# A change to a kernel

A Trainium2 kernel in raw Bass. Each change is traced through the code before it is run; then its result is given, and at the end why.

## The inputs

From the reference program:

~~~python
D_MODEL = 1024
BATCH = 1
SEQ = 256
DEPTH = 2
DEC_BATCH = 8
DEC_SEQ = 4
PAST_LEN = 2048
PAGE_SIZE = 128
N_A_LAYERS = DEPTH // 2
N_B_LAYERS = DEPTH - N_A_LAYERS
N_DENSE = (DEPTH + 1) // 2
N_MOE = DEPTH // 2
CONV_WIDTH = 31
N_HEADS = 16
HEAD_DIM = 64
N_KV_HEADS = 4
GROUP = N_HEADS // N_KV_HEADS
BLOCK = 64
TOP_N = 16
WINDOW = 512
CMP_HIDDEN = 2 * HEAD_DIM
FORCE_SCORE = 1e4
Q_BLOCK = 32
N_BUCKETS = 32
MAX_EXACT = N_BUCKETS // 2
MAX_DISTANCE = 128
D_FF = 2816
N_EXPERTS = 8
TOP_K_EXPERTS = 2
D_FF_EXPERT = 2816
KV_SLOTS = 6
PAGED_SLOTS = 4
EPS = 1e-6
NEG = -1e30
TINY = 1e-30
kernel_name = "yoco_conformer_conv_nsa_decoder_step"
~~~

The reference program's inputs, by name, type and shape:

~~~text
x_prompt: float32 [1, 256, 1024]
x_sample: float32 [8, 4, 1024]
cache_kv: float32 [160, 128, 4, 4, 64]
state_win_kv: float32 [8, 512, 2, 4, 64]
state_conv: float32 [1, 8, 30, 1024]
page_table: int32 [8, 16]
norm_mix: float32 [2, 1024]
norm_ffn: float32 [2, 1024]
norm_kv: float32 [1024]
norm_final: float32 [1024]
conv_w_pw1: float32 [1, 1024, 2048]
conv_b_pw1: float32 [1, 2048]
conv_w_dw: float32 [1, 31, 1024]
conv_b_dw: float32 [1, 1024]
conv_ln_g: float32 [1, 1024]
conv_ln_b: float32 [1, 1024]
conv_w_pw2: float32 [1, 1024, 1024]
conv_b_pw2: float32 [1, 1024]
w_kv: float32 [1024, 1536]
cmp_pos: float32 [2, 64, 64]
cmp_w1: float32 [2, 4096, 128]
cmp_w2: float32 [2, 128, 64]
nsa_w_in: float32 [1, 1024, 1072]
nsa_w_out: float32 [1, 1024, 1024]
rel_bias: float32 [32, 16]
ffn_w_gate: float32 [1, 1024, 2816]
ffn_w_up: float32 [1, 1024, 2816]
ffn_w_down: float32 [1, 2816, 1024]
moe_w_router: float32 [1, 1024, 8]
moe_w_gate: float32 [1, 8, 1024, 2816]
moe_w_up: float32 [1, 8, 1024, 2816]
moe_w_down: float32 [1, 8, 2816, 1024]
~~~

## The kernel

This version passes the check below. Parts that the changes do not touch are left out, as marked.

~~~python
import math
from contextlib import ExitStack
import numpy as np
import concourse.bass as bass
from concourse import mybir
F32 = mybir.dt.float32
I32 = mybir.dt.int32
ALU = mybir.AluOpType
ACT = mybir.ActivationFunctionType
AXX = mybir.AxisListType.X
P = 128
D = 1024
KD = D // P
# ... lines 14 to 17 left out
PAST, PAGE, NPG, NPHYS = 2048, 128, 16, 160
CW = 31
NH, HD, NKV, G = 16, 64, 4, 4
KVC = NKV * HD
# ... lines 22 to 25 left out
NBK = 32
DFF, FC = 2816, 22
NE = 8
GC = 3 * NH
EPS, NEG, TINY, FORCE = 1e-6, -1e30, 1e-30, 1e4
PAIRS = NB // 2
# ... lines 32 to 37 stand in the diff
    nf = np.maximum(n, 1).astype(np.float32)
    large = 16 + (np.log(nf / 16) / math.log(128 / 16) * 16).astype(np.int32)
    return np.where(n < 16, n, np.minimum(large, NBK - 1))
def constants():
    c = {}
    c["ident"] = np.eye(P)
# ... lines 44 to 93 left out
def build(nc, a, out):
    ctx = ExitStack()
    with ctx:
        sem_names = {}
        def sem(name):
            if name not in sem_names:
                sem_names[name] = ctx.enter_context(nc.semaphore(name))
            return sem_names[name]
        base0 = ctx.enter_context(nc.sbuf_tensor("arena", [P, ARENA // 4], F32))
        cursor = [0]
# ... lines 104 to 112 left out
        def take(*shape, parts=P):
            off = cursor[0]
            cursor[0] += int(np.prod(shape))
            return view(off, *shape, parts=parts)
        ring = take(RING, SLOT)
# ... lines 118 to 122 left out
        ident = take(P)
# ... lines 124 to 163 left out
        cursor[0] = R1 + HD * P
# ... lines 165 to 168 left out
        cursor[0] = R1 + 2 * 32 * P
# ... lines 170 to 178 left out
        cursor[0] = CC
# ... lines 180 to 198 left out
        before = take(P)
        flip = take(P)
        earl8 = take(64)
        erow = take(NE)
        assert cursor[0] * 4 <= ARENA
        C1 = CC - 2900
        cursor[0] = C1
# ... lines 206 to 238 left out
        cursor[0] = VHI
# ... lines 240 to 248 left out
        sp = take(2, 4)
# ... lines 250 to 272 left out
        XeT = take(KD, P)
        He = take(FC, P)
        Ye = take(D)
        ee = take(2, 2, P)
# ... lines 277 to 280 left out
        lg = take(3, NE)
        pe8 = take(3, NE)
        rk8 = take(3, NE)
        m8 = take(3, 8)
        mk8 = take(3, NE)
        comb = take(3, NE)
        pfx = take(3, NE)
        far = take(2, 3, NE)
        pick = take(3, 2, NE)
        rid = take(3, 2)
        wgt = take(3, 2)
# ... lines 292 to 302 stand in the diff
        assert top_l0 + D <= C1
        sizes = dict(l0=top_l0, cmp=top_cmp, pa=top_pa, moe=top_moe)
        assert max(sizes.values()) * 4 <= ARENA, (sizes, ARENA // 4)
        ps = ctx.enter_context(nc.psum_tensor("ps", [P, 8, 512], F32))
        xg_dram = nc.dram_tensor("xg_scratch", [(3 * NE + 2) * P, D], F32, kind="Internal").ap()
        yg_dram = nc.dram_tensor("yg_scratch", [3 * NE * P, D], F32, kind="Internal").ap()
# ... lines 309 to 344 left out
        NPRE = len(plan)
        full = [sem(f"ring_full{s}") for s in range(RING)]
        counts, need = [0] * RING, []
# ... lines 348 to 351 left out
        per = [len(range(s, 33, RING)) for s in range(RING)]
        M0 = -(-NPRE // RING) * RING
        START = dict(pw1=0, ffn=8, down=30, kv=41, win=47, wout=51)
        assert START["wout"] + 4 == NPRE
        slot_used = sem("slot_used")
# ... lines 357 to 374 left out
        def shifted(src):
            row, rest = list(src.ap[0]), [list(x) for x in src.ap[1:]]
# ... lines 377 to 381 left out
        def kv_unit(eng, page, pr, u):
# ... lines 383 to 396 left out
            if kt < 4:
                for n, pg in enumerate(pages):
                    row = base0[:, k0 + n * KVC:k0 + (n + 1) * KVC]
# ... lines 400 to 408 left out
        def _(sp):
            def weights(g0, g1):
                for g in range(g0, g1):
                    if g >= RING:
                        sp.wait_ge(slot_used, g - RING + 1)
                    s = g % RING
                    for dst, src in plan[g](ring[:, s, :]):
                        sp.dma_start(dst, src).then_inc(full[s], 16)
            def page(at):
                return sp.value_load(pagesI[0:1, bass.ds(at, 1) if not isinstance(at, int) else slice(at, at + 1)],
                                     min_val=0, max_val=NPHYS - 1)
            sp.dma_start(pagesI, a["page_table"].rearrange("b n -> (b n)").unsqueeze(0)).then_inc(sem("pt_in"), 16)
            for t, (t0, n) in enumerate(TILES):
                src = a["x_prompt"][0, t0:t0 + n] if t < 2 else a["x_sample"].rearrange("b t d -> (b t) d")
                sp.dma_start(xnat[0:n, t, :], src).then_inc(sem("in_x"), 16)
            for j in range(2):
                sp.dma_start(scn[:, j, :], a["state_conv"][0, 4 * j:4 * j + 4].rearrange("b r d -> (b r) d"))\
                   .then_inc(sem("in_x"), 16)
            weights(0, 8)
            sp.wait_ge(sem("pt_in"), 16)
            pages = [page(NPG + n) for n in range(NPG)]
            sp.wait_ge(slot_used, 8)
            for n in range(NPG):
                cmp_page(sp, "cmp_inB", pageB, n, pages[n])
            with sp.Fori(1, NB // 2, 1) as j:
                for h, (name, dst) in enumerate([("cmp_inA", pageA), ("cmp_inB", pageB)]):
                    pages = [page(j * (2 * NPG) + (h * NPG + n)) for n in range(NPG)]
                    sp.wait_ge(sem("cmp_used"), j * 2 + (h - 1))
                    for n, pg in enumerate(pages):
                        cmp_page(sp, name, dst, n, pg)
            sp.wait_ge(sem("cmp_used"), NB - 1)
            for j in range(4):
                sp.dma_start(pw2w[:, j], a["conv_w_pw2"][0][:, j * 256:(j + 1) * 256].rearrange("(k p) n -> p k n", p=P))\
                  .then_inc(sem("pw2_in"), 16)
# ... lines 443 to 449 stand in the diff
            for j in range(2):
                sp.wait_ge(sem("s_unit"), 5 * (PAIRS - 1) + 4 + j)
                weights(START["wout"] + j, START["wout"] + j + 1)
# ... lines 453 to 459 stand in the diff
                    if k < 22:
                        w = a["moe_w_up" if k % 2 else "moe_w_gate"][0]
                        c0 = (k // 2) * 256
                        src = w[bass.ds(e, 1), :, c0:c0 + 256].rearrange("e (k p) n -> p (e k) n", p=P)
                        dst = slot.rearrange("p (k n) -> p k n", k=KD)
                    else:
                        r0 = (k - 22) * 2 * P
                        src = a["moe_w_down"][0][bass.ds(e, 1), r0:r0 + 2 * P, :].rearrange(
# ... lines 468 to 473 stand in the diff
            over = sp.value_load(flag[0:1, 0:1], min_val=0, max_val=1)
            with sp.If(over):
                with sp.Fori(1, 3, 1) as r:
                    with sp.Fori(0, NE, 1) as e:
                        experts(e, r * NE + e)
            for t, (t0, n) in enumerate(TILES):
                sp.wait_ge(sem("y_ready"), t + 1)
                dst = out["y_prompt"][0, t0:t0 + n] if t < 2 else out["y_sample"].rearrange("b t d -> (b t) d")
                sp.dma_start(dst, hN[0:n, t, :]).then_inc(sem("y_stored"), 16)
            sp.wait_ge(sem("y_stored"), 48)
        @block.gpsimd
        def _(gp):
            def page(at):
                return gp.value_load(pagesI[0:1, bass.ds(at, 1) if not isinstance(at, int) else slice(at, at + 1)],
                                     min_val=0, max_val=NPHYS - 1)
            gp.wait_ge(sem("pt_in"), 16)
            gp.wait_ge(sem("x_mm"), KD)
            pages = [page(n) for n in range(NPG)]
            for n, pg in enumerate(pages):
                cmp_page(gp, "cmp_in0", pageA, n, pg)
            gp.wait_ge(sem("pw1_ev"), 4)
            accS = acc[:, :, TP:T].rearrange("p c (b t) -> p c b t", b=NB)
            prod = tprod.rearrange("p c (b t) -> p c b t", b=NB)
            def per_channel(c0):
                return vec[:, c0:c0 + KD].unsqueeze(2).unsqueeze(3).to_broadcast([P, KD, NB, TS])
            nc.gpsimd.tensor_tensor(accS, fullS[:, :, :, 0:TS], per_channel(TAP), ALU.mult).then_inc(sem("tail_acc"), 1)
            gp.wait_ge(sem("tail_acc"), 1)
            nc.gpsimd.tensor_tensor(accS, accS, per_channel(BDW), ALU.add).then_inc(sem("tail_acc"), 1)
            for w in range(1, CW):
                gp.wait_ge(sem("tail_acc"), w + 1)
                nc.gpsimd.tensor_tensor(prod, fullS[:, :, :, w:w + TS], per_channel(TAP + 8 * w), ALU.mult)\
                  .then_inc(sem("tail_prod"), 1)
                gp.wait_ge(sem("tail_prod"), w)
                nc.gpsimd.tensor_tensor(accS, accS, prod, ALU.add).then_inc(sem("tail_acc"), 1)
            gp.wait_ge(sem("cmp_used"), NB)
            nc.gpsimd.tensor_copy(tail.rearrange("p c (b r) -> p c b r", b=NB), fullS[:, :, :, TS:])\
              .then_inc(sem("tail_ready"), 1)
            gp.wait_ge(sem("convout_ready"), 3)
            gp.dma_start(out["conv_prompt"][0, 0], convo[0:30, 0, :]).then_inc(sem("stored"), 16)
            for j in range(2):
                gp.dma_start(out["conv_sample"][0, 4 * j:4 * j + 4].rearrange("b r d -> (b r) d"),
                             convo[0:120, 1 + j, :]).then_inc(sem("stored"), 16)
            gp.wait_ge(sem("stored"), 48)
            nc.gpsimd.memset(zero, 0.0).then_inc(sem("zero_made"), 1)
            gp.wait_ge(sem("zero_made"), 1)
# ... lines 519 to 525 stand in the diff
            gp.wait_ge(sem("wout_done"), 1)
            gain = a["norm_final"]
            gp.dma_start(gam, bass.AP(tensor=gain.tensor, offset=gain.offset, ap=[[0, P], [1, D]])).then_inc(sem("gam_in"), 16)
            gp.wait_ge(sem("xg_zero"), 26 * 16)
            gp.wait_ge(sem("rid_ready"), 1)
            for t, (t0, n) in enumerate(TILES):
                gp.wait_ge(sem("xr_ev"), t + 1)
                for j in range(2):
                    gp.indirect_dma_start(out=xg_dram[:, :],
                                          out_offset=bass.IndirectOffsetOnAxis(ap=ridI[0:n, 2 * t + j:2 * t + j + 1], axis=0),
                                          in_=Xn[0:n, t, :], in_offset=None).then_inc(sem("xg_out"), 16)
            gp.wait_ge(sem("y_all"), 1)
            for t, (t0, n) in enumerate(TILES):
                for j in range(2):
                    gp.indirect_dma_start(out=Gs[0:n, t, j, :], out_offset=None, in_=yg_dram[:, :],
                                          in_offset=bass.IndirectOffsetOnAxis(ap=ridI[0:n, 2 * t + j:2 * t + j + 1], axis=0))\
                      .then_inc(sem(f"g_in{t}"), 16)
        @block.scalar
        def _(act):
            sc = nc.scalar
            link = Link(act, "act_chain")
            act.dma_start(ident, a["ident"]).then_inc(sem("in_ident"), 16)
# ... lines 548 to 550 left out
            for v, r0, n in rows:
                src = v.rearrange("(n p) -> n p", p=P) if len(v.shape) == 1 else v.rearrange("a (n p) -> (a n) p", p=P)
                act.dma_start(vrow[r0:r0 + n, 0, :], src).then_inc(sem("in_vec"), 16)
# ... lines 554 to 577 left out
            for u in range(4):
                act.wait_ge(slot_used, START["pw1"] + 2 * u + 2)
# ... lines 580 to 586 left out
            def hidden_out(b):
                act.wait_ge(sem("cmp_used"), b + 1)
                bk = 2 * (b % 2)
                sc.activation(hid, ps[:, bk:bk + 2, 0:P], ACT.Copy).then_inc(sem("hid_ev"), 1)
# ... lines 591 to 597 left out
            def blocks_out(b):
                act.wait_ge(sem("co_mm"), b + 1)
                sc.activation(kcT[:, :, b, :], ps[:, 5, 0:2 * NBLK].rearrange("p (a b) -> p a b", a=2), ACT.Copy)
                sc.activation(vc[:, b, :], ps[0:NBLK, 5, 256:256 + KVC], ACT.Copy).then_inc(sem("co_ev"), 1)
# ... lines 602 to 609 left out
            sc.activation(pbias, ps[:, 5, 254:256], ACT.Copy).then_inc(sem("pb_ready"), 1)
# ... lines 611 to 613 left out
            for b in range(1, NB - 1):
                hidden_out(b)
                if b == NB - 2:
                    act.wait_ge(sem("ln_sum"), 1)
                    sc.activation(rstd, ps[:, 6, 0:T], ACT.Copy, scale=1.0 / D).then_inc(sem("ln_mean"), 1)
# ... lines 619 to 649 left out
            def tails_out(j):
                act.wait_ge(sem("convo_mm"), j + 1)
                n, bk = (30 if j == 0 else 120), (2, 6, 2)[j]
                sc.activation(convo[0:n, j, :], ps[0:n, bk:bk + 2, :].rearrange("p a b -> p (a b)"), ACT.Copy)\
# ... lines 654 to 658 left out
            for u in range(11):
                act.wait_ge(slot_used, START["ffn"] + 2 * u + 2)
                if u >= 2:
                    act.wait_ge(sem("ffn_ev"), u - 1)
                bk = 4 * (u % 2)
                sc.activation(e0[:, u % 2], ps[:, bk:bk + 2, 0:T], ACT.Silu).then_inc(sem("ffn_exp"), 1)
# ... lines 665 to 670 stand in the diff
            act.wait_ge(sem("toe_ev"), 1)
            act.dma_start(toe_dram, toe).then_inc(sem("toe_out"), 16)
            act.wait_ge(sem("toe_out"), 16)
            skew = bass.AP(tensor=toe_dram.tensor, offset=0, ap=[[1, P], [TOE, NH], [1, 2 * P]])
            act.wait_ge(sem("stored"), 48)
            act.dma_start(Tflip, skew).then_inc(sem("toe_in"), 16)
            for j in range(6):
                act.wait_ge(slot_used, START["kv"] + j + 1)
                bk = 4 * (j % 2)
                sc.activation(kv[:, 0:2, j * KVC:(j + 1) * KVC], ps[:, bk:bk + 2, 0:KVC], ACT.Copy)
                for r in range(4):
                    c0 = j * KVC + r * HD
                    ins = sc.activation(kv[0:TSN, 2, c0:c0 + HD], ps[32 * r:32 * r + 32, bk + 2, 0:HD], ACT.Copy)
# ... lines 684 to 694 left out
            for s in range(2):
                act.wait_ge(sem("kt_mm"), s + 1)
                sc.activation(KT[:, s], ps[:, 4 + 2 * s:6 + 2 * s, 0:T], ACT.Copy).then_inc(sem("kt_ev"), 1)
# ... lines 698 to 702 left out
            for j in range(4):
                act.wait_ge(slot_used, START["win"] + j + 1)
# ... lines 705 to 718 left out
            sc.activation(part, ps[:, 0, 0:P], ACT.Copy).then_inc(sem("pch_ready"), 1)
            act.wait_ge(sem("pcmp_used"), 2)
            sc.activation(chid, ps[:, 1, 0:16], ACT.Silu, bias=pbias[:, 0:1])
            sc.activation(chidV, ps[:, 1, 16:32].rearrange("p (k n) -> p k n", k=NKV).unsqueeze(2).to_broadcast([P, NKV, NH, 4]),
                          ACT.Silu, bias=pbias[:, 1:2]).then_inc(sem("pch_ready"), 1)
# ... lines 724 to 734 left out
            def pa_turned(i):
                w, nk = i % 2, P * (i % 2 + 1)
                act.wait_ge(sem("pa_tr"), i + 2)
                sc.activation(PTp[:, w].rearrange("p (q i) c -> p q (i c)", q=2)[:, :, 0:2 * nk],
                              ps[:, 4:6, 0:2 * nk], ACT.Copy).then_inc(sem("pa_pt"), 1)
# ... lines 740 to 746 left out
            sc.activation(PTc, ps[0:64, 6, 0:2 * P].rearrange("p (a b) -> p a b", a=2), ACT.Copy).then_inc(sem("pa_pt"), 1)
# ... lines 748 to 791 left out
            for t, (t0, n) in enumerate(TILES):
                act.wait_ge(sem("hn_mm"), t + 1)
                bk = 2 * (t % 2)
                sc.activation(hN[0:n, t, :], ps[0:n, bk:bk + 2, :].rearrange("p a b -> p (a b)"), ACT.Copy)\
                  .then_inc(sem("hn_ev"), 1)
            def rows_in(n):
                act.wait_ge(sem("xt_mm"), n)
                sc.activation(XeT, ps[:, 0:2, :].rearrange("p a (b c) -> p (a b) c", c=P), ACT.Copy).then_inc(sem("xe_ev"), 1)
            def next_rows(n):
                act.dma_start(XeN, xg_dram[bass.ds(n * P, P), :] if not isinstance(n, int) else xg_dram[n * P:(n + 1) * P, :])\
                   .then_inc(sem("xe_in"), 16)
            act.wait_ge(sem("xg_out"), 6 * 16)
            next_rows(0)
            rows_in(1)
            next_rows(1)
            def experts(turn):
                for u in range(11):
                    v = turn * 11 + u
                    act.wait_ge(slot_used, turn * EPAD + (M0 + 2 * u + 2))
                    act.wait_ge(sem("gu_ev"), v + 1)
                    sc.activation(ee[:, u % 2], ps[:, 2 + u % 2, 0:2 * P], ACT.Silu).then_inc(sem("gu_exp"), 1)
# ... lines 813 to 832 stand in the diff
                sc.activation(Gs[0:n, t, 0, :], hN[0:n, t, :], ACT.Square, accum_out=ssq[0:n, t:t + 1])\
                  .then_inc(sem("fin_sq"), 1)
                act.wait_ge(sem("fin_sq"), t + 1)
                sc.activation(ssq[0:n, t:t + 1], ssq[0:n, t:t + 1], ACT.Sqrt, scale=1.0 / D, bias=eps[0:n, :])\
                  .then_inc(sem("fin_root"), 1)
# ... lines 838 to 840 left out
        def _(dve):
# ... lines 842 to 848 left out
            for c in range(KD):
                dve.wait_ge(sem("x_mm"), c + 1)
                link(v.tensor_copy(hT[:, c, :], ps[:, 1 + c % 4, 0:T]))
                v.tensor_tensor(acc[:, c, :], hT[:, c, :], hT[:, c, :], ALU.mult)\
# ... lines 853 to 857 left out
            def norm_tail(n):
                dve.wait_ge(sem("norm_root"), n + 1)
                link(v.reciprocal(rstd, rstd))
                for c in range(KD):
                    col = NORM[n] + c
                    v.scalar_tensor_tensor(out=xnT[:, c, :], in0=hT[:, c, :], scalar=vec[:, col:col + 1],
                                           in1=rstd, op0=ALU.mult, op1=ALU.mult).then_inc(sem("norm_out"), 1)
            def norm(n, sq):
                for c in (slice(0, KD // 2), slice(KD // 2, KD)):
                    v.tensor_tensor(sq[:, c, :], hT[:, c, :], hT[:, c, :], ALU.mult).then_inc(sem("norm_sq"), 1)
# ... lines 868 to 910 left out
            for c in halves:
                link(v.tensor_tensor(acc[:, c, :], acc[:, c, :], every, ALU.subtract))
                v.tensor_tensor(sqc[:, c, :], acc[:, c, :], acc[:, c, :], ALU.mult).then_inc(sem("ln_centred"), 1)
            dve.wait_ge(sem("ln_root"), 1)
            link(v.reciprocal(rstd, rstd))
            for c in halves:
                v.tensor_tensor(acc[:, c, :], acc[:, c, :], every, ALU.mult).then_inc(sem("ln_hat"), 1)
            for j in range(4):
                dve.wait_ge(sem("pw2_mm"), j + 1)
                for c in range(2):
                    cc = 2 * j + c
                    ins = v.scalar_tensor_tensor(out=hT[:, cc, :], in0=ps[:, 2 * j + c, 0:T],
                                                 scalar=vec[:, BPW2 + cc:BPW2 + cc + 1], in1=hT[:, cc, :],
                                                 op0=ALU.add, op1=ALU.add)
                link(ins)
            norm(1, acc)
            for u in range(11):
                dve.wait_ge(sem("ffn_exp"), u + 1)
                e, bk = e0[:, u % 2], 4 * (u % 2)
                v.tensor_tensor(Hf[:, 2 * u:2 * u + 2, :], e, ps[:, bk + 2:bk + 4, 0:T], ALU.mult)\
                 .then_inc(sem("ffn_ev"), 1)
            dve.wait_ge(slot_used, START["down"] + 11)
            link(v.tensor_tensor(hT, hT, ps[:, :, 0:T], ALU.add))
            dve.wait_ge(sem("in_att"), 25 * 16)
            v.memset(rel33[NBK:NBK + 1, :], NEG)
            v.tensor_tensor(RB.rearrange("p (b h t) -> p b h t", b=2, h=NH),
                            rel4.unsqueeze(1).unsqueeze(3).to_broadcast([P, 2, NH, 4]),
                            ownt.unsqueeze(1).unsqueeze(1).to_broadcast([P, 2, NH, 4]), ALU.mult)\
             .then_inc(sem("rb_ready"), 1)
            norm(2, acc)
            dve.wait_ge(sem("stored"), 48)
            for c in range(KD):
                ins = v.scalar_tensor_tensor(out=xnQ[:, c, :], in0=hT[:, c, :], scalar=vec[:, MIX1 + c:MIX1 + c + 1],
                                             in1=rstd, op0=ALU.mult, op1=ALU.mult)
            ins.then_inc(sem("xq_ready"), 1)
            for kvi in range(2):
# ... lines 947 to 953 stand in the diff
            link(v.tensor_scalar(mneg, maskc, -1.0, -NEG, ALU.add, ALU.mult))
            link(v.tensor_tensor(biasc, ps[:, 4, 0:8 * NH].rearrange("p (a b c) -> p a b c", a=2, b=4),
                                 mneg.unsqueeze(3).to_broadcast([P, 2, 4, NH]), ALU.add))
            v.memset(Qbd, 0.0).then_inc(sem("prep1"), 1)
            dve.wait_ge(sem("prep1"), 1)
            dve.wait_ge(sem("q_ev"), 4)
            qv = QT[:, :, TP:T].rearrange("p (a g) (b t) -> p a g b t", a=2, b=NB)
            for q in range(2):
                for pr in range(2):
                    s = slice(64 * q, 64 * q + 64)
# ... lines 964 to 966 left out
            for pr in range(PAIRS):
                dve.wait_ge(sem("gs_mm"), PAIRS)
                tmp = small[:, 16:64].rearrange("p (h b) -> p h b", h=NH)
                link(v.tensor_tensor(tmp, ps[:, 6, pr * GC:(pr + 1) * GC].rearrange("p (h b) -> p h b", h=NH),
                                     rowh.unsqueeze(2).to_broadcast([P, NH, 3]), ALU.mult))
                link(v.tensor_reduce(gateS[:, pr, :], tmp.rearrange("p h b -> p b h"), AXX, ALU.add))
            v.memset(small[:, 0:1], 0.0).then_inc(sem("prep_done"), 1)
            dve.wait_ge(sem("pco_mm"), 1)
            link(v.tensor_reduce(ofhead, ident[0:64, 0:64].rearrange("p (h n) -> p h n", n=4), AXX, ALU.add))
            for pr in range(2):
                value = ps[0:64, 5, 2 * HD * pr:2 * HD * pr + 2 * HD].rearrange("p (q d) -> p q d", q=2)
                of = ofhead[:, 8 * pr:8 * pr + 8].rearrange("p (q g) -> p g q", q=2)
                ins = v.tensor_tensor(Vz[:, pr], value.unsqueeze(1).to_broadcast([64, G, 2, HD]),
                                      of.unsqueeze(3).to_broadcast([64, G, 2, HD]), ALU.mult)
            ins.then_inc(sem("vz_ready"), 1)
            def blocks_in():
# ... lines 983 to 986 left out
                v.tensor_tensor(Pc, Pc, mc.unsqueeze(3).to_broadcast([P, 2, NH, 4]), ALU.subtract)                 .then_inc(sem("pa_max"), 1)
            def blocks_out():
# ... lines 989 to 994 left out
                v.tensor_tensor(Pc, Pc, cs.unsqueeze(3).to_broadcast([P, 2, NH, 4]), ALU.mult).then_inc(sem("pa_p"), 1)
# ... lines 996 to 1000 left out
            def back(i):
# ... lines 1002 to 1006 left out
                gate = gateP[:, qt, :].rearrange("p (a q g n) -> p a q g n", a=2, q=2, n=3)[:, pr, :, g, 1:3]
                each = sp[:, w, :].rearrange("p (q b) -> p q b", q=2)
                link(v.tensor_tensor(each, each, gate, ALU.mult))
                v.tensor_tensor(Sp[:, w, :, :, 0:nk], Sp[:, w, :, :, 0:nk],
                                each.unsqueeze(3).to_broadcast([P, 2, 2, nk]), ALU.mult).then_inc(sem("pa_p"), 1)
# ... lines 1012 to 1030 left out
            def blocks(pr):
# ... lines 1032 to 1034 left out
                v.tensor_reduce(sm[:, 0:1], x, AXX, ALU.max, negate=True).then_inc(sem("sc_max"), 1)
# ... lines 1036 to 1038 left out
                v.tensor_scalar(Pcs, x, sm[:, 1:2], None, ALU.mult).then_inc(sem("pc_ready"), 1)
                dve.wait_ge(sem("pc_ready"), 2 * pr + 1)
                v.tensor_scalar(x, Pcs, gateS[:, pr, 0:1], None, ALU.mult).then_inc(sem("pc_ready"), 1)
# ... lines 1042 to 1053 left out
            for pr in range(PAIRS):
                sel = selb[:, pr % 2, :]
                for kt in range(4):
                    dve.wait_ge(sem("s_unit"), 5 * pr + kt + 1)
                    bk = 4 + kt % 2
                    v.scalar_tensor_tensor(out=Sx[:, kt * 512:(kt + 1) * 512].rearrange("p (b l) -> p b l", b=8),
                                           in0=ps[:, bk, :].rearrange("p (b l) -> p b l", b=8), scalar=b31,
                                           in1=sel[:, 8 * kt:8 * kt + 8].unsqueeze(2).to_broadcast([P, 8, BLOCK]),
                                           op0=ALU.add, op1=ALU.add).then_inc(sem("s_ev"), 1)
# ... lines 1063 to 1066 left out
                v.tensor_tensor(Sx[:, NS:NS + 4], Sx[:, NS:NS + 4], maskw, ALU.add).then_inc(sem("s_ev"), 1)
# ... lines 1068 to 1077 left out
                v.tensor_reduce(sm[:, 4:5], smx[:, 5:7], AXX, ALU.max, negate=True).then_inc(sem("s_max"), 1)
# ... lines 1079 to 1104 left out
            for j in range(4):
                dve.wait_ge(slot_used, START["wout"] + j + 1)
                ins = v.tensor_tensor(hT[:, 2 * j:2 * j + 2, :], hT[:, 2 * j:2 * j + 2, :], ps[:, 2 * j:2 * j + 2, 0:T],
                                      ALU.add)
            ins.then_inc(sem("wout_done"), 1)
            dve.wait_ge(sem("wout_done"), 1)
            norm(3, sqM)
# ... lines 1112 to 1116 left out
            v.tensor_reduce(m8[:, :, 0:1], lg, AXX, ALU.max, negate=True).then_inc(sem("rt_max"), 1)
            si, sj = lg.unsqueeze(3).to_broadcast([P, 3, NE, NE]), lg.unsqueeze(2).to_broadcast([P, 3, NE, NE])
            link(v.tensor_tensor(rkB, sj, si, ALU.is_equal))
            for t in range(3):
                ins = v.tensor_tensor(rkB[:, t], rkB[:, t], earl8.rearrange("p (a b) -> p a b", a=NE), ALU.mult)
            v.tensor_tensor(rkA, sj, si, ALU.is_gt)
            link(v.memset(small[:, 6:7], 0.0))
            link(v.tensor_tensor(rkA, rkA, rkB, ALU.add))
            link(v.tensor_reduce(rk8, rkA, AXX, ALU.add))
            v.tensor_scalar(mk8, rk8, 2.0, None, ALU.is_lt).then_inc(sem("mk_ready"), 1)
            dve.wait_ge(sem("mk_ready"), 1)
            link(v.memset(pfx, 0.0))
# ... lines 1129 to 1139 stand in the diff
            link(ins)
            gath = rkA.rearrange("p t a b -> p t (a b)")[:, :, 0:2 * NE].rearrange("p t (j e) -> p t j e", j=2)
# ... lines 1142 to 1147 stand in the diff
            link(v.reciprocal(m8[:, :, 1:2], m8[:, :, 1:2]))
# ... lines 1149 to 1157 stand in the diff
                    dve.wait_ge(sem("gu_exp"), g + 1)
                    x, bk = ee[:, u % 2], 2 + u % 2
                    if u == 0:
                        dve.wait_ge(slot_used, turn * EPAD + M0)
# ... lines 1162 to 1169 stand in the diff
                with dve.Fori(1, 3, 1) as r:
                    with dve.Fori(0, NE, 1) as e:
                        turn = r * NE + e
                        experts(e, turn)
            fin = Link(dve, "final_chain")
            dve.wait_ge(sem("gam_in"), 16)
            for t, (t0, n) in enumerate(TILES):
                dve.wait_ge(sem(f"g_in{t}"), 32)
                for j in range(2):
                    ins = v.scalar_tensor_tensor(out=hN[0:n, t, :], in0=Gs[0:n, t, j, :], scalar=wgt[0:n, t, j:j + 1],
                                                 in1=hN[0:n, t, :], op0=ALU.mult, op1=ALU.add)
# ... lines 1181 to 1183 left out
            for t, (t0, n) in enumerate(TILES):
                dve.wait_ge(sem("fin_root"), t + 1)
                fin(v.reciprocal(ssq[0:n, t:t + 1], ssq[0:n, t:t + 1]))
                v.scalar_tensor_tensor(out=hN[0:n, t, :], in0=hN[0:n, t, :], scalar=ssq[0:n, t:t + 1], in1=gam[0:n, :],
                                       op0=ALU.mult, op1=ALU.mult).then_inc(sem("y_ready"), 1)
        @block.tensor
        def _(pe):
            mm, tr = nc.tensor.matmul, nc.tensor.transpose
# ... lines 1192 to 1206 left out
            tr(ps[:, 7, 256:380], vrow[0:124, 2, :], ident[0:124, 0:124]).then_inc(sem("vec_mm"), 1)
# ... lines 1208 to 1226 left out
            def slot(g):
                s, n = need[g]
                pe.wait_ge(full[s], n)
                return ring[:, s, :]
            def cols_view(s):
                return s.rearrange("p (k n) -> p k n", k=KD)
# ... lines 1233 to 1237 left out
            def gated(name, g0, units, first, second):
                for u in range(units):
# ... lines 1240 to 1242 left out
                    for j, off in enumerate((first, second)):
# ... lines 1244 to 1246 left out
                        ins.then_inc(slot_used, 1)
# ... lines 1248 to 1347 left out
            for k in range(11):
# ... lines 1349 to 1353 left out
                ins.then_inc(slot_used, 1)
            norm_sums(2, acc)
            pe.wait_ge(sem("in_att"), 25 * 16)
            pe.wait_ge(sem("rb_ready"), 1)
# ... lines 1358 to 1362 left out
            for j in range(6):
# ... lines 1364 to 1378 left out
                ins.then_inc(slot_used, 1)
# ... lines 1380 to 1387 left out
            for j in range(4):
                if j == 2:
                    pe.wait_ge(sem("kt_ev"), 2)
                w = cols_view(slot(START["win"] + j))
# ... lines 1392 to 1394 left out
                ins.then_inc(slot_used, 1)
# ... lines 1396 to 1406 left out
            x = cpbuf.rearrange("p s b (k d) -> p (s b k) d", k=NKV)
            for i in range(16):
                for kvi in range(2):
                    for half in range(2):
                        d, r = 2 * i + half, 2 * kvi + half
# ... lines 1412 to 1418 stand in the diff
            ins.then_inc(sem("pcmp_used"), 1)
            pe.wait_ge(sem("pch_ready"), 2)
            for k in range(NKV):
                pr, q = divmod(k, 2)
                mm(ps[64 * q:64 * q + 64, 4, pr * 4:(pr + 1) * 4], w2[:, 0, :], chid[:, k * 4:(k + 1) * 4],
# ... lines 1424 to 1430 left out
            for at in range(2 * G):
                for t in range(2):
                    ins = mm(blocks[:, t, at // G, :, at % G, :], QT[:, at, t * P:(t + 1) * P], kcTp[:, at // G],
                             start=True, stop=True, skip_group_check=True)
            ins.then_inc(sem("pa_qk"), 1)
            pe.wait_ge(sem("toe_in"), 16)
            def qk(i):
                g, (pr, qt) = i // 4, divmod(i % 4, 2)
# ... lines 1439 to 1462 left out
            def pv(i):
# ... lines 1464 to 1468 left out
                mm(ps[:, bk, 0:P], Vz[:, pr, g].rearrange("p q d -> p (q d)"), PTc[:, qt, :], start=True, stop=False,
                   skip_group_check=True)
# ... lines 1471 to 1497 left out
            def block_scores(pr):
                if pr:
                    pe.wait_ge(sem("ot_ev"), pr - 1)
                for b2, a2, r in quarters:
                    mm(ps[r, 6, 0:NBLK], query(pr, b2, a2), kcT[:, a2, 2 * pr + b2, :], start=True, stop=False,
                       skip_group_check=True)
# ... lines 1504 to 1534 left out
            def outputs_turned(pr):
                pe.wait_ge(sem("o_ready"), pr + 1)
                tr(ps[:, 6, P:2 * P], Od.rearrange("p a d -> p (a d)"), ident).then_inc(sem("ot_mm"), 1)
# ... lines 1538 to 1543 left out
            for pr in range(PAIRS):
# ... lines 1545 to 1551 left out
                for j in range(2):
# ... lines 1553 to 1555 left out
                    ins = mm(ps[:, 7, 32 * j:32 * j + 32], RB, ohs[:, WIN:WIN + TSN], start=False, stop=True,
                             skip_group_check=True)
# ... lines 1558 to 1579 left out
                for i in range(16):
                    for b2, a2, r in quarters:
                        mm(ps[r, 7, 0:P], PTa[:, i, r], Vp[:, b2, i, a2 * P:(a2 + 1) * P], start=(i == 0), stop=False,
                           skip_group_check=True)
# ... lines 1584 to 1593 left out
                for b2, a2, r in quarters:
                    ins = mm(ps[r, 7, 2 * P:3 * P], PTn[:, 2, r], vc[:, 2 * pr + b2, a2 * P:(a2 + 1) * P], start=True, stop=True,
                             skip_group_check=True)
# ... lines 1597 to 1599 left out
            for j in range(4):
# ... lines 1601 to 1603 left out
                ins.then_inc(slot_used, 1 if j < 3 else 1 + M0 - NPRE)
# ... lines 1605 to 1612 left out
            def rows_turned(t):
                t0, n = TILES[t]
                for c in range(KD):
                    ins = tr(ps[0:n, 2 * (t % 2) + c // 4, (c % 4) * P:(c % 4 + 1) * P], xnT[:, c, t0:t0 + n], ident)
# ... lines 1617 to 1632 left out
            for t, (t0, n) in enumerate(TILES):
                if t == 2:
                    pe.wait_ge(sem("hn_ev"), 1)
                for c in range(KD):
                    ins = tr(ps[0:n, 2 * (t % 2) + c // 4, (c % 4) * P:(c % 4 + 1) * P], hT[:, c, t0:t0 + n], ident)
                ins.then_inc(sem("hn_mm"), 1)
            def rows_in(n):
                pe.wait_ge(sem("xe_in"), n * 16)
# ... lines 1641 to 1657 stand in the diff
                                ins = mm(dst, w[:, k, c * P:(c + 1) * P], XeT[:, k, :], start=(k == 0), stop=(k == KD - 1))
                        ins.then_inc(slot_used, 1)
                rows_in(turn + 2)
# ... lines 1661 to 1667 stand in the diff
                                     start=(k == 0 and kk == 0), stop=(k == 10 and kk == 1))
                    ins.then_inc(slot_used, 1 if k < 10 else 1 + EPAD - 33)
            pe.wait_ge(sem("hn_ev"), 3)
# ... lines 1671 to 1678 stand in the diff
                with pe.Fori(1, 3, 1) as r:
                    with pe.Fori(0, NE, 1) as e:
                        experts(r * NE + e)
ARENA = 207 * 1024
_OUTS = [("y_prompt", (1, TP, D)), ("y_sample", (NB, TS, D)), ("kv_prompt", (1, TP, 4, NKV, HD)),
         ("win_prompt", (1, TP, 2, NKV, HD)), ("conv_prompt", (1, 1, CW - 1, D)), ("kv_sample", (NB, TS, 4, NKV, HD)),
# ... lines 1685 to 1700 left out
~~~

## The check

Each version is built for the chip and then run in the instruction-level simulator with its race detector on. The run must end, and the outputs must be finite and agree with the reference within bounds. A version can fail by a data race, a semaphore race, a deadlock, NaN or inf, wrong values, a read of memory that it has not written, or a refusal by the build. The simulator fills memory that was never written with NaN and refuses most reads of bytes that still belong to an earlier tile. The race detector takes semaphore waits and drains, with what follows from them, as order. Queue order serves between TensorE's matmuls and transposes, except in the row-tile case below; on another engine it does not order a compute instruction's write after an earlier compute instruction's read, whatever the distance. It also counts as data races, when nothing orders them, two engines on one PSUM bank and 32-partition quadrant, reads included; two matmuls from different row tiles of one tiling mode into one bank and quadrant; and two Pool instructions in which different Q7 cores both read or both write the same 16 partitions, the cores being counted from each operand's start partition. A wait on an engine's compute instruction covers its earlier compute instructions. Most reads of SBUF or PSUM bytes last written under another tensor's name are refused, padding included.

## Change 1, to the kernel above

~~~diff
--- before.py
+++ after.py
@@ -32,6 +32,8 @@
 RING = 5
 SLOT = 2048
 EPAD = 35
+CAP = P - 32
+YZERO = 22 * 16
 TOE = 2 * P + P - 1
 def bucket(dist):
     n = np.maximum(dist, 0)
@@ -292,11 +294,22 @@
         ssq = take(3)
         rkA = take(3, NE, NE)
         rkB = take(3, NE, NE)
+        HT = He.rearrange("p a b -> p (a b)")[:, 0:11 * 2 * CAP].rearrange("p (u c) -> p u c", u=11)
+        key8 = take(NE)
+        rank8 = take(NE)
+        place = take(2, NE)
+        cap8 = take(NE)
+        room8 = take(NE)
+        sort8 = take(NE, NE)
+        order8 = take(NE)
+        orderI = base0[0:1, cursor[0]:cursor[0] + NE].bitcast(I32)
+        cursor[0] += NE
         flag = base0[:, cursor[0]:cursor[0] + 1].bitcast(I32)
         flagf = base0[:, cursor[0] + 1:cursor[0] + 2]
         ridI = base0[:, cursor[0] + 2:cursor[0] + 8].bitcast(I32)
         cursor[0] += 8
         sqM = take(KD, T)
+        Hs = sqM.rearrange("p a b -> p (a b)")[:, 0:4 * P].rearrange("p (a b c) -> p a b c", a=2, b=2)
         top_moe = cursor[0]
         assert top_moe <= CC
         zero = view(top_l0, D)
@@ -443,7 +456,7 @@
             sp.wait_ge(sem("cmp_used"), NB)
             weights(8, START["wout"])
             sp.wait_ge(sem("xg_zero"), 26 * 16)
-            sp.wait_ge(sem("y_put"), 16 * 16)
+            sp.wait_ge(sem("y_put"), YZERO)
             for pr in range(PAIRS):
                 for u in range(0, 10, 2):
                     kv_unit(sp, page, pr, u)
@@ -453,7 +466,8 @@
             sp.wait_ge(sem("pt_tr"), 6 * PAIRS)
             weights(START["wout"] + 2, NPRE)
             sp.wait_ge(sem("o_mm"), PAIRS)
-            def experts(e, turn):
+            def experts(j, turn):
+                e = sp.value_load(orderI[0:1, bass.ds(j, 1)], min_val=0, max_val=NE - 1)
                 for k in range(33):
                     sp.wait_ge(slot_used, turn * EPAD + (M0 + k - RING + 1))
                     slot = ring[:, k % RING, :]
@@ -468,6 +482,7 @@
                             "e (k p) n -> p (e k) n", p=P)
                         dst = slot.rearrange("p (k n) -> p k n", k=2)
                     sp.dma_start(dst, src).then_inc(full[k % RING], 16)
+            sp.wait_ge(sem("rid_ready"), 2)
             with sp.Fori(0, NE, 1) as e:
                 experts(e, e)
             sp.wait_ge(sem("flag_ready"), 1)
@@ -519,7 +534,7 @@
             for b in range(3 * NE + 2):
                 gp.dma_start(xg_dram[b * P:(b + 1) * P, :], zero).then_inc(sem("xg_zero"), 16)
             gp.wait_ge(sem("xg_zero"), 26 * 16)
-            gp.wait_ge(sem("y_put"), 16 * 16)
+            gp.wait_ge(sem("y_put"), YZERO)
             for pr in range(PAIRS):
                 for u in range(1, 10, 2):
                     kv_unit(gp, page, pr, u)
@@ -665,6 +680,8 @@
             act.wait_ge(sem("zero_made"), 1)
             for b in range(NE, 3 * NE):
                 act.dma_start(yg_dram[b * P:(b + 1) * P, :], zero).then_inc(sem("y_put"), 16)
+            for b in (1, 2, 3, 5, 6, 7):
+                act.dma_start(yg_dram[b * P + CAP:(b + 1) * P, :], zero[0:P - CAP]).then_inc(sem("y_put"), 16)
             norm(2)
             act.wait_ge(sem("toe_mm"), 1)
             sc.activation(toe, ps[0:NH, 3, 0:TOE], ACT.Copy).then_inc(sem("toe_ev"), 1)
@@ -813,20 +830,45 @@
                 rows_in(turn + 2)
                 next_rows(turn + 2)
                 act.wait_ge(slot_used, turn * EPAD + (M0 + 33))
-                act.wait_ge(sem("y_put"), turn * 16 + 16 * 16)
+                act.wait_ge(sem("y_put"), turn * 48 + YZERO)
                 sc.activation(Ye, ps[:, 4:6, :].rearrange("p a b -> p (a b)"), ACT.Copy).then_inc(sem("y_ev"), 1)
                 act.wait_ge(sem("y_ev"), turn + 2)
-                act.dma_start(yg_dram[bass.ds(turn * P, P), :], Ye).then_inc(sem("y_put"), 16)
-            with act.Fori(0, NE, 1) as e:
-                experts(e)
+                for r0, n in ((0, 48), (48, 48), (96, 32)):
+                    act.dma_start(yg_dram[bass.ds(turn * P + r0, n), :], Ye[r0:r0 + n, :]).then_inc(sem("y_put"), 16)
+            def fewer(n, turn):
+                def columns_in(u):
+                    act.wait_ge(sem("ht_mm"), n * 11 + (u + 1))
+                    sc.activation(HT[:, u, :], ps[:, 7, 0:2 * CAP], ACT.Copy).then_inc(sem("ht_ev"), 1)
+                for u in range(11):
+                    if u:
+                        columns_in(u - 1)
+                    act.wait_ge(slot_used, turn * EPAD + (M0 + 2 * u + 2))
+                    act.wait_ge(sem("gu_ev"), turn * 11 + (u + 1))
+                    sc.activation(ee[:, u % 2, 0, :], ps[:, 2 + u % 2, 0:P], ACT.Silu)
+                    sc.activation(ee[64:, u % 2, 1, :], ps[0:64, 2 + u % 2, 2 * P:3 * P], ACT.Silu).then_inc(sem("gu_exp"), 1)
+                rows_in(turn + 2)
+                next_rows(turn + 2)
+                columns_in(10)
+                act.wait_ge(slot_used, turn * EPAD + (M0 + 33))
+                act.wait_ge(sem("y_put"), turn * 48 + YZERO)
+                y = Ye[:, 0:3 * 256].rearrange("p (g c) -> p g c", g=3)
+                sc.activation(y, ps[:, 4:7, 0:256], ACT.Copy).then_inc(sem("y_ev"), 1)
+                act.wait_ge(sem("y_ev"), turn + 2)
+                for g in range(3):
+                    act.dma_start(yg_dram[bass.ds(turn * P + 32 * g, 32), :].rearrange("t (j c) -> j t c", j=4), y[:, g, :])\
+                       .then_inc(sem("y_put"), 16)
+            with act.Fori(0, 2, 1) as h:
+                experts(h * 4)
+                with act.Fori(0, 3, 1) as s:
+                    fewer(h * 3 + s, h * 4 + (s + 1))
             act.wait_ge(sem("flag_ready"), 1)
             over = act.value_load(flag[0:1, 0:1], min_val=0, max_val=1)
             with act.If(over):
                 with act.Fori(1, 3, 1) as r:
                     with act.Fori(0, NE, 1) as e:
                         experts(r * NE + e)
-                act.wait_ge(sem("y_put"), 16 * 16 + 3 * NE * 16)
-            act.wait_ge(sem("y_put"), 16 * 16 + NE * 16)
+                act.wait_ge(sem("y_put"), YZERO + 3 * NE * 48)
+            act.wait_ge(sem("y_put"), YZERO + NE * 48)
             act.sem_inc(sem("y_all"), 1)
             for t, (t0, n) in enumerate(TILES):
                 act.wait_ge(sem("summed"), t + 1)
@@ -947,7 +989,7 @@
                 c0 = 80 * kvi
                 first, second = (ident[:, c:c + 16].rearrange("p (b k) -> p k b", k=NKV) for c in (c0, c0 + 32))
                 ins = v.tensor_tensor(fold[:, kvi, :].rearrange("p (k b) -> p k b", k=NKV), first, second, ALU.add)
-            ins.then_inc(sem("fold_made"), 1)
+            ins.then_inc(sem("rb_ready"), 1)
             dve.wait_ge(sem("bias_mm"), 1)
             v.tensor_copy(b31, ps[:, 5, 0:1])
             mneg = small[:, 8:16].rearrange("p (a b) -> p a b", a=2)
@@ -1129,11 +1171,26 @@
             dve.wait_ge(sem("pfx_mm"), 1)
             v.tensor_copy(pfx[:, 0:2, :], ps[:, 5, 0:16].rearrange("p (t e) -> p t e", t=2))
             link(v.tensor_copy(pfx[0:TSN, 2, :], ps[0:TSN, 5, 16:24]))
-            for r in range(2):
-                ins = v.tensor_scalar(far[:, r], pfx, float(P * (r + 1)), float((NE - 1) * P), ALU.is_ge, ALU.mult)
-            link(ins)
-            v.tensor_tensor(pfx, pfx, erow.unsqueeze(1).to_broadcast([P, 3, NE]), ALU.add)
+            count = ps[:, 5, 24:32]
+            link(v.scalar_tensor_tensor(out=key8, in0=count, scalar=float(NE * P), in1=erow, op0=ALU.mult, op1=ALU.subtract))
+            link(v.tensor_tensor(sort8, key8.unsqueeze(1).to_broadcast([P, NE, NE]),
+                                 key8.unsqueeze(2).to_broadcast([P, NE, NE]), ALU.is_gt))
+            link(v.tensor_reduce(rank8, sort8, AXX, ALU.add))
+            v.tensor_scalar(cap8, rank8, 2.0, float(P - CAP), ALU.is_lt, ALU.mult)
+            v.tensor_scalar(place[:, 1], rank8, 1.0, 3.0, ALU.is_equal, ALU.mult)
+            link(v.scalar_tensor_tensor(out=place[:, 0], in0=rank8, scalar=2.0, in1=rank8, op0=ALU.is_ge, op1=ALU.subtract))
+            link(v.scalar_tensor_tensor(out=key8, in0=rank8, scalar=5.0, in1=place[:, 0], op0=ALU.is_ge, op1=ALU.subtract))
+            v.tensor_scalar(cap8, cap8, float(CAP), None, ALU.add)
+            link(v.tensor_tensor(place[:, 0], key8, place[:, 1], ALU.add))
+            v.tensor_scalar(room8, cap8, -1.0, float(NE * P), ALU.mult, ALU.add)
+            link(v.tensor_tensor(pfx, pfx, cap8.unsqueeze(1).to_broadcast([P, 3, NE]), ALU.subtract))
+            link(v.tensor_scalar(place[:, 1], place[:, 0], float(P), None, ALU.mult))
+            link(v.tensor_scalar(far[:, 1], pfx, float(P), float((NE - 1) * P), ALU.is_ge, ALU.mult))
+            link(v.scalar_tensor_tensor(out=far[:, 0], in0=pfx, scalar=0.0, in1=room8.unsqueeze(1).to_broadcast([P, 3, NE]),
+                                        op0=ALU.is_ge, op1=ALU.mult))
+            link(v.tensor_tensor(place[:, 0], place[:, 1], cap8, ALU.add))
             link(v.tensor_tensor(far[:, 0], far[:, 0], far[:, 1], ALU.add))
+            link(v.tensor_tensor(pfx, pfx, place[:, 0].unsqueeze(1).to_broadcast([P, 3, NE]), ALU.add))
             link(v.tensor_tensor(pfx, pfx, far[:, 0], ALU.add))
             for j in range(2):
                 ins = v.tensor_scalar(pick[:, :, j, :], rk8, float(j), None, ALU.is_equal)
@@ -1142,6 +1199,12 @@
             link(v.tensor_tensor(gath, pick, pfx.unsqueeze(2).to_broadcast([P, 3, 2, NE]), ALU.mult))
             link(v.tensor_reduce(rid, gath, AXX, ALU.add))
             v.tensor_copy(ridI, rid.rearrange("p t j -> p (t j)")).then_inc(sem("rid_ready"), 1)
+            row = place[0:1, 1]
+            link(v.tensor_tensor(sort8[0:1], row.unsqueeze(1).to_broadcast([1, NE, NE]),
+                                 erow[0:1].unsqueeze(2).to_broadcast([1, NE, NE]), ALU.is_equal))
+            link(v.tensor_tensor(sort8[0:1], sort8[0:1], erow[0:1].unsqueeze(1).to_broadcast([1, NE, NE]), ALU.mult))
+            link(v.tensor_reduce(order8[0:1], sort8[0:1], AXX, ALU.add))
+            v.tensor_scalar(orderI, order8[0:1], 1.0 / P, None, ALU.mult).then_inc(sem("rid_ready"), 1)
             dve.wait_ge(sem("rt_exp"), 1)
             link(v.tensor_tensor(pe8, pe8, mk8, ALU.mult))
             link(v.tensor_reduce(m8[:, :, 1:2], pe8, AXX, ALU.add))
@@ -1149,9 +1212,9 @@
             link(v.tensor_tensor(comb, pe8, m8[:, :, 1:2].to_broadcast([P, 3, NE]), ALU.mult))
             link(v.tensor_tensor(pick, pick, comb.unsqueeze(2).to_broadcast([P, 3, 2, NE]), ALU.mult))
             link(v.tensor_reduce(wgt, pick, AXX, ALU.add))
-            v.tensor_reduce(flagf, ps[:, 5, 24:32], AXX, ALU.max).then_inc(sem("cnt_ready"), 1)
-            dve.wait_ge(sem("cnt_ready"), 1)
-            v.tensor_scalar(flag, flagf, float(P), None, ALU.is_gt).then_inc(sem("flag_ready"), 1)
+            link(v.tensor_tensor(key8, ps[:, 5, 24:32], cap8, ALU.subtract))
+            link(v.tensor_reduce(flagf, key8, AXX, ALU.max))
+            v.tensor_scalar(flag, flagf, 0.0, None, ALU.is_gt).then_inc(sem("flag_ready"), 1)
             def experts(e, turn):
                 for u in range(11):
                     g = turn * 11 + u
@@ -1162,8 +1225,19 @@
                     v.tensor_tensor(He[:, 2 * u:2 * u + 2, :], x,
                                     ps[:, bk, 2 * P:].rearrange("p (a b) -> p a b", a=2), ALU.mult)\
                      .then_inc(sem("gu_ev"), 1)
-            with dve.Fori(0, NE, 1) as e:
-                experts(e, e)
+            def fewer(n, turn):
+                for u in range(11):
+                    x, w, bk = ee[:, u % 2], u % 2, 2 + u % 2
+                    dve.wait_ge(sem("gu_exp"), turn * 11 + (u + 1))
+                    if u >= 2:
+                        dve.wait_ge(sem("ht_mm"), n * 11 + (u - 1))
+                    v.tensor_tensor(Hs[:, w, 0, :], x[:, 0, :], ps[:, bk, P:2 * P], ALU.mult)
+                    v.tensor_tensor(Hs[64:, w, 1, :], x[64:, 1, :], ps[64:, bk, 2 * P:3 * P], ALU.mult)\
+                     .then_inc(sem("gu_ev"), 1)
+            with dve.Fori(0, 2, 1) as h:
+                experts(h, h * 4)
+                with dve.Fori(0, 3, 1) as s:
+                    fewer(h * 3 + s, h * 4 + (s + 1))
             dve.wait_ge(sem("flag_ready"), 1)
             over = dve.value_load(flag[0:1, 0:1], min_val=0, max_val=1)
             with dve.If(over):
@@ -1412,7 +1486,7 @@
                         ins = mm(ps[32 * r:32 * r + 32, 0, 0:P], x[:, :, d], w1[:, kvi, d, :], start=(i == 0),
                                  stop=(i == 15), skip_group_check=True)
             ins.then_inc(sem("pcmp_used"), 1)
-            pe.wait_ge(sem("fold_made"), 1)
+            pe.wait_ge(sem("rb_ready"), 2)
             pe.wait_ge(sem("pch_ready"), 1)
             for kvi in range(2):
                 ins = mm(ps[:, 1, 16 * kvi:16 * kvi + 16], part, fold[:, kvi, :], start=True, stop=True)
@@ -1641,17 +1715,17 @@
                 for c in range(KD):
                     ins = tr(ps[:, c // 4, (c % 4) * P:(c % 4 + 1) * P], XeN[:, c * P:(c + 1) * P], ident)
                 ins.then_inc(sem("xt_mm"), 1)
+            def eslot(turn, k):
+                s = k % RING
+                pe.wait_ge(full[s], turn * (16 * per[s]) + (counts[s] + 16 * (k // RING + 1)))
+                return ring[:, s, :]
             def experts(turn):
-                def eslot(k):
-                    s = k % RING
-                    pe.wait_ge(full[s], turn * (16 * per[s]) + (counts[s] + 16 * (k // RING + 1)))
-                    return ring[:, s, :]
                 pe.wait_ge(sem("xe_ev"), turn + 1)
                 for u in range(11):
                     pe.wait_ge(sem("gu_ev"), turn * 11 + (u + 1))
                     bk = 2 + u % 2
                     for j in range(2):
-                        w = cols_view(eslot(2 * u + j))
+                        w = cols_view(eslot(turn, 2 * u + j))
                         for c in range(2):
                             dst = ps[:, bk, (2 * j + c) * P:(2 * j + c + 1) * P]
                             for k in range(KD):
@@ -1661,7 +1735,7 @@
                 pe.wait_ge(sem("y_ev"), turn + 1)
                 pe.wait_ge(sem("gu_ev"), turn * 11 + 13)
                 for k in range(11):
-                    w = eslot(22 + k).rearrange("p (k n) -> p k n", k=2)
+                    w = eslot(turn, 22 + k).rearrange("p (k n) -> p k n", k=2)
                     for kk in range(2):
                         for c in range(2):
                             ins = mm(ps[:, 4 + c, :], He[:, 2 * k + kk, :], w[:, kk, 512 * c:512 * (c + 1)],
@@ -1671,8 +1745,59 @@
             rows_in(1)
             pe.sem_inc(sem("y_ev"), 1)
             pe.sem_inc(sem("gu_ev"), 2)
-            with pe.Fori(0, NE, 1) as e:
-                experts(e)
+            def fewer(n, turn):
+                def quarter(j):
+                    return slice(32 * j, 32 * j + 32)
+                def columns_out(u):
+                    pe.wait_ge(sem("gu_ev"), turn * 11 + (u + 3))
+                    if u:
+                        pe.wait_ge(sem("ht_ev"), n * 11 + u)
+                    tr(ps[:, 7, 0:P], Hs[:, u % 2, 0, :], ident)
+                    tr(ps[:, 7, P:2 * CAP], Hs[64:, u % 2, 1, :], ident[64:, 64:]).then_inc(sem("ht_mm"), 1)
+                pe.wait_ge(sem("xe_ev"), turn + 1)
+                for u in range(11):
+                    pe.wait_ge(sem("gu_ev"), turn * 11 + (u + 1))
+                    bk = 2 + u % 2
+                    gate = cols_view(eslot(turn, 2 * u))
+                    for k in range(KD):
+                        for j in range(4):
+                            g, h = divmod(j, 2)
+                            mm(ps[quarter(j), bk, 0:P], XeT[:, k, quarter(g)], gate[:, k, h * P:(h + 1) * P], start=(k == 0),
+                               stop=(k == KD - 1), skip_group_check=True)
+                    if u:
+                        columns_out(u - 1)
+                    up = cols_view(eslot(turn, 2 * u + 1))
+                    for k in range(KD):
+                        for j in range(4):
+                            m, h = divmod(j, 2)
+                            ins = mm(ps[quarter(j), bk, 2 * P:3 * P], XeT[:, k, quarter(2)], (gate, up)[m][:, k, h * P:(h + 1) * P],
+                                     start=(k == 0), stop=(k == KD - 1), skip_group_check=True)
+                    ins.then_inc(slot_used, 1)
+                    for k in range(KD):
+                        for j in range(4):
+                            g, h = divmod(j, 2)
+                            ins = mm(ps[quarter(j), bk, P:2 * P], XeT[:, k, quarter(g)], up[:, k, h * P:(h + 1) * P], start=(k == 0),
+                                     stop=(k == KD - 1), skip_group_check=True)
+                    ins.then_inc(slot_used, 1)
+                rows_in(turn + 2)
+                pe.wait_ge(sem("y_ev"), turn + 1)
+                for k in range(11):
+                    if k == 1:
+                        columns_out(10)
+                    if k in (0, 10):
+                        pe.wait_ge(sem("ht_ev"), n * 11 + (10 if k == 0 else 11))
+                    w = eslot(turn, 22 + k).rearrange("p (k n) -> p k n", k=2)
+                    for kk in range(2):
+                        for g in range(3):
+                            for j in range(4):
+                                ins = mm(ps[quarter(j), 4 + g, 0:256], HT[:, k, 64 * g + 32 * kk:64 * g + 32 * kk + 32],
+                                         w[:, kk, 256 * j:256 * (j + 1)], start=(k == 0 and kk == 0), stop=(k == 10 and kk == 1),
+                                         skip_group_check=True)
+                    ins.then_inc(slot_used, 1 if k < 10 else 1 + EPAD - 33)
+            with pe.Fori(0, 2, 1) as h:
+                experts(h * 4)
+                with pe.Fori(0, 3, 1) as s:
+                    fewer(h * 3 + s, h * 4 + (s + 1))
             pe.wait_ge(sem("flag_ready"), 1)
             over = pe.value_load(flag[0:1, 0:1], min_val=0, max_val=1)
             with pe.If(over):
~~~

### Trace

1. Hunks in order.
- Constants: `CAP` = 96 and `YZERO` = 352.
- Buffers: `HT` aliases `He`. There are eight small new tiles plus `orderI`, 128 words together. `Hs` aliases `sqM`.
- SP: waits on `YZERO`, `experts` loads its expert number from `orderI`, and there is a new wait `rid_ready` 2.
- Pool: waits on `YZERO`.
- ACT: six partial zero DMAs, three stores per turn, `fewer`, and a loop of 2×(1+3) turns.
- DVE: `fold_made` becomes `rb_ready`; ranking, placement, `orderI`, flag and `fewer` are added.
- PE: wait `rb_ready` 2, `eslot` hoisted, `fewer` on banks 2 to 7 with `ht_mm` and `ht_ev`.

2. Space. The new tiles add 512 bytes to `top_moe`, which `assert top_moe <= CC` guards. `CC` is left out, so no total can be formed. `HT` needs 11·192 = 2112 of `He`'s 2816 words. `Hs` needs 512 words of `KD*T`. Both views fit.

3. Do the `y_put` counts agree? The zero DMAs are 16 + 6 = 22, so 352 = `YZERO`. Each turn adds 3·16 = 48 in both forms. Turn 0 waits 352, turn 4 waits 544, and the end waits 352 + 384 = 736, or 352 + 1152 when over. Each wait asks for the full sum of everything issued, except the 736 that still follows 1504 when over and is already met, so partial DMA counts cannot meet it early. Partial zeros cover rows 96 to 127 of blocks 1, 2, 3, 5, 6, 7, and small turns store rows 0 to 95. The zero source is `zero[0:32]`, and SP and Pool wait for all 22 before loading over that space.

4. Is `rb_ready` ambiguous? DVE increments it at `RB`, then at `fold`. PE waits 1, later 2. One in-order engine gives both increments, so each wait has one meaning. `rid_ready` goes to 1 at `ridI` and 2 at `orderI`; Pool needs 1 and SP needs 2.

5. Ranking arithmetic. `sort8[i,j]` = key[j] > key[i], and the sum over j is the rank of i. The key is count·1024 − `erow`; the old formula `pfx + erow` with far 7·128 implies `erow` = 128e, so keys are distinct. Place by hand:
- rank 0: 0 → 0 → 0.
- rank 1: −1 → 1 → 1+3 = 4.
- rank 2: −1 → 1; rank 4: −3 → 3.
- rank 5: −4 → 1+4 = 5; rank 7: −6 → 7.

Turns 0 and 4 take ranks 0 and 1, exactly those with cap 128. The rest have 96.

6. Row ids. With position p below cap: p − cap + 128·place + cap = 128·place + p. At p ≥ cap, room adds 1024 − cap, giving block place+8 at row p − cap. At p − cap ≥ 128, another 896 gives block place+16, row p − cap − 128. The overflow loops use turn r·8+j with expert `orderI[j]`, which matches. `order8[i]` sums 128·e where 128·place[e] = 128·i, and scaling by 1/128 gives the exact integer. The flag is max(count − cap) > 0, consistent.

7. DVE hazards inside the chain, since queue order does not protect a write after a read. `cap8` and `place[:,1]` are unlinked but followed by the linked `place[:,0]`. The second `key8` follows the linked `sort8` read. In-place `cap8 + 96` is covered by the next `link`, ahead of `room8`. `place[:,1]` is rewritten after its reader was linked, and `place[:,0]` after `place[:,1]`'s link. `sort8[0:1]` is rewritten after `rank8`'s link. The last `key8` follows all readers. Each has one PSUM input at most. Bank 5 is next written by PE after `gu_ev` 13, which DVE reaches only after the flag.

8. PE `fewer`, gate and up. Quarter j of bank 2+u%2 holds token group g, feature half h, from K=128 operands, M=32, N=128. Columns 0:128 finish k=7 before columns 256:384 start, and those before 128:256 start. A start clears bits of its bank and quadrant, but the earlier group is already complete and its data stays. The middle group gives gate on partitions 0 to 63 and up on 64 to 127 for group 2. ACT moves gate to `ee[64:, ..., 1, :]`, and DVE multiplies with `ps[64:, ...]`. Only written halves are read.

9. Transposes. The first gives columns 32(2g+h)+t for g=0,1. The second, from 64 partitions with `ident[64:, 64:]`, gives 128+32h+t. Together that is 64g+32h+t, which the down product reads as `64*g+32*kk`. Could the two conflict in bank 7 as different row tiles? One uses all 128 rows, the other the 64-row tile at 64, so they are not two row tiles of one mode, and their bytes are disjoint. In the expert turns the opposite 64-row tile never writes there.

10. Hand-off, n=0, turn 1. `columns_out(0)` waits `gu_ev` 14: two presets plus 11 plus unit 0. ACT's `columns_in(0)` waits `ht_mm` 1, before its silu for u=1. DVE at u=2 waits `ht_mm` 1, so `Hs` slot 0 is read. Middle, u=5: `columns_out(5)` waits `ht_ev` 5, which `columns_in(4)` gave before silu 5. Last: down k=0 waits `ht_ev` 10 and reads only unit 0; k=1 issues `columns_out(10)`; k=10 waits 11. ACT meanwhile passes `rows_in`, already fed by PE, then `columns_in(10)`. No cycle appears.

11. Turn boundaries. Units 10 and 0 share bank 2, `ee` slot 0 and `Hs` slot 0, and `gu_ev >= turn*11+1` alone covers only the previous unit 9. PE waited `turn*11+13` inside the preceding `columns_out(10)`, and ACT waited `slot_used` 33; DVE's `gu_exp` follows from ACT's wait on the new turn's PE work. That orders all three. `columns_out(0)` with n>0 has no `ht_ev` wait, but k=10 before it waited for all 11.

12. `He` and `HT`. Turn 0's PE reads of `He` end before ACT passes `M0+33`, ahead of its `HT` writes. At turn 4, DVE waits `slot_used` 4·35+M0 before writing `He`, which includes turn 3's final down product. The overflow turns rely on the same wait.

13. Ring. The gate slot is released after the mixed group, the up slot after the last; 2u+2 is reached once both are done. Down k=10 adds 3, so `M0+33` means all done. Per-slot `full` targets are unchanged.

14. Output. Bank 4+g, quarter j holds 256 columns at 256j. ACT copies banks 4 to 6 after `M0+33`; the next turn's PE waits `y_ev` turn+1. The store pairs a [4,32,256] DRAM pattern with a [128,256] SBUF source: the same element order, 32j+t, and the same count. The Trainium skill's DMA page describes descriptor splitting from each side's own slowest dim, here k=4, with the semaphore still rising by 16. Whether the builder insists on equal shapes is not shown. The SBUF side steps partitions in dim 0 only.

15. Weighing. No race, wrong index or cycle was found. What remains is the unseen `CC` margin and the unequal DMA shapes. The riskiest access is ACT's `HT` write over `He`, closed by `act.wait_ge(slot_used, turn * EPAD + (M0 + 33))`. The forecast is a pass.

Verdict before the run: it passes the check (chance of passing: 80 in 100).

### Result

The version failed with a semaphore race.

~~~text
SemaphoreRace: The program ends on core 0 but no engine of the core is ordered after these semaphore increments. Wait for each on core 0 before the program ends (a plain Pool drain also waits for Pool's own DMAs):
  semaphore $217 xe_in: Activation (I-5050) (incremented it to 160)
~~~

## Trying a fix

The message says that Activation's increment of `xe_in` to 160 has nothing ordered after it at the end. `next_rows` runs twice before the turns and once in each of eight, so ten loads reach 160. PE's last wait, `rows_in(9)`, asks for 144; the tenth load only prefetches an unused block. Before the change, each turn ended with one store of all 128 rows of `Ye` after that load, on the same queue and over all 16 engines, so the `y_put` wait also covered every engine's `xe_in` increment. Turn 7 is now `fewer`, whose stores through `rearrange("t (j c) -> j t c", j=4)` have outer size 4 and so use four engines. The increments on the other twelve have no successor. A repair can supply a wait for 160, and for 416 when `over`. ACT before `y_all` is the best place: the later gathers then follow it too.

~~~diff
--- before.py
+++ after.py
@@ -868,5 +868,7 @@
                     with act.Fori(0, NE, 1) as e:
                         experts(r * NE + e)
+                act.wait_ge(sem("xe_in"), (3 * NE + 2) * 16)
                 act.wait_ge(sem("y_put"), YZERO + 3 * NE * 48)
+            act.wait_ge(sem("xe_in"), (NE + 2) * 16)
             act.wait_ge(sem("y_put"), YZERO + NE * 48)
             act.sem_inc(sem("y_all"), 1)
~~~

Ten loads give exactly 160, and 26 give 416 in the `over` branch, so both waits can be met. ACT issued those loads itself and nothing they need comes later, so no cycle arises. No space or other count moves. In the `over` case the wait for 160 is harmless, since the later increments follow those it counts. What remains is a second fault behind this one, such as in the four-way stores or the transposes in bank 7. Chance of passing: 88 in 100.

The patched version passed the check.

The run confirms that the added waits satisfy the check; the patched version was not run on a chip. They cure the missing wait and keep the whole change. The cause's "and 416 when `over`" asks for more than is needed: that branch ends in `experts`, whose stores of 48, 48 and 32 rows use 16 engines. No run shown tests the 416 wait alone.

## Why change 1 failed

The deciding rule is the Trainium skill's, on its DMA page: each engine's semaphore write lands only after that engine's earlier writes, while the sequencer posts the share of unused engines at once. Protection before the change was therefore only a side effect of the full-width store and its awaited `y_put`. Pool's later gathers and SP's stores are awaited too, but they run through other rings, and no wait orders them after that load. Nothing later reads that `XeN` load when `over` is 0, so harm on a chip is unclear.

The trace in hindsight. Step 14 stopped short. It rightly wrote "here k=4, with the semaphore still rising by 16" but used this only to worry about equal shapes. It never asked what the old 16-engine store had been ordering. Step 3 recounted `y_put` to 352, 544 and 736 correctly, but no step did the same for `xe_in`. Step 10 stopped at "`rows_in`, already fed by PE".

The printed code showed it. ACT issues `next_rows(turn + 2)` after `rows_in(turn + 2)`, so the issue count always runs one ahead of the awaited count. With k = 4 already on the page, the DMA page's warning that completion is not FIFO per issuing engine applied directly.

Step 15 therefore forecast a pass with no race found, which the run refuted, and named the wrong riskiest place, the `HT` write over `He`. The unequal DMA shapes that it feared were accepted, since the patched version keeps them and passes. Step 1 miscounted the buffers: there are seven small new tiles plus `orderI` (`key8`, `rank8`, `place`, `cap8`, `room8`, `sort8`, `order8`), though the 128 words are right.

To carry over. When a change reshapes the last awaited DMA on a queue so that it uses fewer engines, compare, for each earlier DMA semaphore, the total issued with the highest value awaited, because the old full-width DMA may have been the only thing covering a prefetch that nobody consumes.
